# A change to a kernel

A Trainium2 kernel in raw Bass. Each change is traced through the code before it is run; then its result is given, and at the end why.

## The inputs

From the reference program:

~~~python
D_MODEL = 1024
BATCH = 1
SEQ = 1024
DEPTH = 1
DEC_BATCH = 1
DEC_SEQ = 64
PAST_LEN = 512
CHUNK = 64
HEAD_DIM = 64
WINDOW = 128
BAND_CHUNKS = WINDOW // CHUNK
N_HEADS_A = 8
N_KV_A = 2
GROUP_A = N_HEADS_A // N_KV_A
N_HEADS_B = 8
N_BUCKETS = 32
MAX_DISTANCE = 128
Q_BLOCK = 128
D_FF = 2816
PLE_DIM = 256
EPS = 1e-6
NEG = -1e30
A_WIDTH = N_HEADS_A * HEAD_DIM
B_WIDTH = N_HEADS_B * HEAD_DIM
IN_WIDTHS = (A_WIDTH, N_KV_A * HEAD_DIM, N_KV_A * HEAD_DIM, B_WIDTH, B_WIDTH, B_WIDTH, N_HEADS_B)
IN_WIDTH = sum(IN_WIDTHS)
kernel_name = 'chunk_streaming_swa_fox_hybrid_step'
~~~

The reference program's inputs, by name, type and shape:

~~~text
x_prompt: float32 [1, 1024, 1024]
x_sample: float32 [1, 64, 1024]
cache_a_k: float32 [1, 1, 128, 2, 64]
cache_a_v: float32 [1, 1, 128, 2, 64]
cache_b_k: float32 [1, 1, 512, 8, 64]
cache_b_v: float32 [1, 1, 512, 8, 64]
cache_b_logf: float32 [1, 1, 512, 8]
p_prompt: float32 [1, 1, 1024, 256]
p_sample: float32 [1, 1, 64, 256]
ffn1_norm: float32 [1, 1024]
ffn1_w_in: float32 [1, 1024, 5632]
ffn1_w_out: float32 [1, 2816, 1024]
mix_norm: float32 [1, 1024]
w_in: float32 [1, 1024, 2312]
b_forget: float32 [1, 8]
q_norm_a: float32 [1, 64]
k_norm_a: float32 [1, 64]
q_norm_b: float32 [1, 64]
k_norm_b: float32 [1, 64]
sink_a: float32 [1, 8]
rel_bias: float32 [32, 8]
w_branch_a: float32 [1, 512, 1024]
w_branch_b: float32 [1, 512, 1024]
w_branch_gate: float32 [1, 1024, 2048]
w_out: float32 [1, 1024, 1024]
ffn2_norm: float32 [1, 1024]
ffn2_w_in: float32 [1, 1024, 5632]
ffn2_w_out: float32 [1, 2816, 1024]
ple_norm: float32 [1, 1024]
w_ple_gate: float32 [1, 1024, 1024]
w_ple_proj: float32 [1, 256, 1024]
~~~

## The kernel

This version passes the check below. Parts that the changes do not touch are left out, as marked.

~~~python
from contextlib import ExitStack
import itertools
import math
import numpy as np
import concourse.bass as bass
from concourse import mybir
F32 = mybir.dt.float32
F32R = mybir.dt.float32r
ALU = mybir.AluOpType
ACT = mybir.ActivationFunctionType
AX = mybir.AxisListType
P = 128
D_MODEL, D_FF, PLE_DIM = 1024, 2816, 256
SEQ, DEC, PAST, WINDOW = 1024, 64, 512, 128
TOK = SEQ + DEC
# ... lines 16 to 19 left out
KD = D_MODEL // P
CH = [(0, 364), (364, 364), (728, 360)]
# ... lines 22 to 30 left out
W_RING = 3
WARM_UP = 14
FINAL_SPLITS = {0: 1, 12: 2, 18: 3}
STAT_STEPS = {2: (0, 1), 3: (2,)}
U_FFN = FF_GROUPS * 6
E_GROUP = 4 * NCH + 8 * NCH
E_FFN = FF_GROUPS * E_GROUP
U_MIX = 3 + PAIRS + 3 * PAIRS
E_MIX = 2 * NCH
U_MERGE, S_MERGE, E_MERGE = 8 * 4, 6 * 4, 4 * (2 * 4 * NCH + 8 * NCH)
FFN1 = dict(u=0, s=0, e=0)
MIX = dict(u=U_FFN, s=U_FFN, e=E_FFN)
MERGE = dict(u=MIX["u"] + U_MIX, s=MIX["s"] + U_MIX, e=MIX["e"] + E_MIX - 2 * NCH)
FFN2 = dict(u=MERGE["u"] + U_MERGE, s=MERGE["s"] + S_MERGE, e=MERGE["e"] + E_MERGE)
PLE = dict(u=FFN2["u"] + U_FFN, s=FFN2["s"] + U_FFN, e=FFN2["e"] + E_FFN)
N_UNITS = PLE["u"] + 10
H_FFN = FF_GROUPS * 2 * NCH
H_MERGE = KD * NCH
MIX_UNITS = [("ka", 0, 1), ("va", 0, 2), ("qa", 0, 3), ("f", 0, 0), ("qa", 1, 4), ("qa", 2, 5), ("kb", 0, 8),
             ("qa", 3, 6), ("qb", 0, 7), ("vb", 0, 9)]
for _p in range(1, PAIRS):
    MIX_UNITS += [("qb", _p, 7 + 3 * _p), ("kb", _p, 8 + 3 * _p), ("vb", _p, 9 + 3 * _p)]
# ... lines 53 to 58 stand in the diff
        for bs in ((0, 1), (2, 3), (4, 5), (6, 7), (QB,)):
            parts, values = [], []
            for i, b in enumerate(bs):
                at = 256 * i
                if b == QB:
                    keys = [("cache", 0, WINDOW, 0), ("new", SEQ, DEC, WINDOW)]
                    vals = [("cache", 0, P, 0), ("new", QB, DEC, P)]
                elif b == 0:
                    keys, vals = [("new", 0, P, 0)], [("new", 0, P, 0)]
                else:
                    keys = [("new", (b - 1) * P, 2 * P, at)]
                    vals = [("new", b - 1, P, at), ("new", b, P, at + P)]
                parts.append(dict(b=b, at=at, width=sum(k[2] for k in keys), keys=keys, bias0=P if b == 0 else 0,
                                  ocol=0 if b == QB else (b % 4) * P))
                values += [(i, v, n == 0, n == len(vals) - 1) for n, v in enumerate(vals)]
            items.append(dict(branch="a", pair=t, tile=t, rows=DEC if bs[0] == QB else P, parts=parts, values=values,
                              opens=bs[0] in (0, 4, QB), first=True, last=True, diagonal=False,
                              out={3: (0, 512), 7: (512, 512), QB: (SEQ, DEC)}.get(bs[-1])))
    for p in range(PAIRS):
        for b in (7, 6, 5, 4, 3, 2, 1, 0, QB):
            total = KEYS_S if b == QB else (b + 1) * P
            for k0 in range(0, total, 512):
# ... lines 81 to 83 left out
                n_blocks, last = (w + P - 1) // P, k0 + w == total
                values = [(0, ("cache", j, P, j * P) if cache else ("new", QB if b == QB else k0 // P + j, min(w, P), j * P),
                           k0 == j == 0, last and j == n_blocks - 1) for j in range(n_blocks)]
                part = dict(b=b, at=0, width=w, keys=[(src, col, w, 0)], f0=k0, ocol=0 if b == QB else (b % 4) * P)
                items.append(dict(branch="b", pair=p, tile=PAIRS + p, rows=DEC if b == QB else P, parts=[part],
                                  values=values, opens=b in (7, 3, QB) and k0 == 0, first=k0 == 0, last=last,
                                  diagonal=last, total=total,
                                  out={4: (512, 512), 0: (0, 512), QB: (SEQ, DEC)}.get(b) if last else None))
# ... lines 92 to 102 left out
ROUNDS = list(itertools.accumulate(it["last"] for it in ITEMS))
MASKS = list(itertools.accumulate(it["branch"] == "b" and it["diagonal"] for it in ITEMS))
N_EVACS = EVACS[-1]
def take_table():
    done, total = [], 0
    for slot in range(N_SLOTS):
        if slot < DENSE:
            goal = PRODUCTS * (slot + 1)
        elif slot < DENSE + FIRST_B:
            goal = PRODUCTS * DENSE + 6 * NCH * PRODUCTS * (slot - DENSE + 1) // FIRST_B
        else:
            per, n = 3 * NCH * PRODUCTS, min(slot - DENSE - FIRST_B + 1, 3 * ITEMS_B)
            goal = PRODUCTS * DENSE + 6 * NCH * PRODUCTS + per * n // ITEMS_B
            gates = min(max(slot - DENSE - FIRST_B + 1 - 3 * ITEMS_B, 0), ITEMS_B)
            goal += 2 * NCH * PRODUCTS * gates // ITEMS_B
# ... lines 118 to 120 left out
N_CHUNKS = NCH * (len(MIX_UNITS) - 2)
assert TAKEN[-1] == N_CHUNKS * PRODUCTS
def slot_of(product):
    return next(slot for slot in range(N_SLOTS) if TAKEN[slot] > product)
CHUNK_END = [slot_of((x + 1) * PRODUCTS - 1) for x in range(N_CHUNKS)]
CHUNKS_AT = {slot: [x for x in range(N_CHUNKS) if CHUNK_END[x] == slot] for slot in range(N_SLOTS)}
UNIT_START = {n: slot_of(NCH * (n - 2) * PRODUCTS) for n in range(2, len(MIX_UNITS))}
UNIT_END = {n: CHUNK_END[NCH * (n - 2) + NCH - 1] for n in range(2, len(MIX_UNITS))}
def stat_table():
    uses, normed, slot = {}, [], -1
    def use(ready, what):
        nonlocal slot
        slot = max(ready, slot + 1)
# ... lines 134 to 140 left out
    for n, (kind, pair, _) in enumerate(MIX_UNITS):
        if n >= 2 and kind[0] in "qk":
            for c in range(NCH):
                sums(n, c, CHUNK_END[NCH * (n - 2) + c] + 1)
        if kind[0] == "v" and n >= 2 or n == 2:
# ... lines 146 to 150 left out
ST_AT, NORMED, TURNED = stat_table()
# ... lines 152 to 155 left out
def norm_needed(g):
    it = ITEMS[g]
    need = 0
    for part in it["parts"]:
        q_end = min(part["b"] * P + it["rows"], TOK)
        k_end = max([col + width for src, col, width, _ in part["keys"] if src == "new"], default=0)
        for kind, end in (("q" + it["branch"], q_end), ("k" + it["branch"], k_end)):
            n = UNIT_OF[kind, 0 if kind == "ka" else it["pair"]]
# ... lines 164 to 176 left out
Q_SIDE = {n: pair % 2 for n, (kind, pair, _) in enumerate(MIX_UNITS) if kind[0] == "q"}
K_SIDE = {n: 0 if kind == "ka" else 1 - pair % 2 for n, (kind, pair, _) in enumerate(MIX_UNITS) if kind[0] == "k"}
V_SIDE = {n: 1 if kind == "va" else pair % 2 for n, (kind, pair, _) in enumerate(MIX_UNITS) if kind[0] == "v"}
for _n, _side in Q_SIDE.items():
    if _n > 2 and (MIX_UNITS[_n][0], MIX_UNITS[_n][1]) != ("qa", 1):
        _kind, _pair, _ = MIX_UNITS[_n]
# ... lines 183 to 185 left out
class At:
    def __init__(self, base, step=0, i=0):
        self.base, self.step, self.i = base, step, i
    def __add__(self, k):
        return At(self.base + k, self.step, self.i)
    def __sub__(self, k):
        return self + (-k)
    def times(self, k):
        return At(self.base * k, self.step * k, self.i)
    def over(self, k):
        assert self.step % k == 0
        return At(self.base // k, self.step // k, self.i)
    def mod(self, k):
        assert self.step % k == 0
        return self.base % k
    @property
    def v(self):
        return self.base + self.i * self.step if self.step else self.base
def build(nc, x_t, w_units, gains, head_gains, b_forget, sinks, rel_table, constants,
          cache_ak, cache_av, cache_bk, cache_bv, cache_logf, ple_t,
          y_out, ka_out, va_out, kb_out, vb_out, logf_out):
    with ExitStack() as ctx:
        def sem(name):
            return ctx.enter_context(nc.semaphore(name))
# ... lines 210 to 215 left out
        def tensor(name, shape, at=None, dt=F32):
            n = 4 * int(np.prod(shape[1:]))
            if at is None:
                at = place(n)
            return nc.alloc_sbuf_tensor_at(name, list(shape), dt, offset=at), (at + n + 31) // 32 * 32
        x_at = place(4 * KD * TOK)
        x, _ = tensor("x", [P, KD, TOK], x_at)
        h_hi, _ = tensor("h_hi", [P, KD, TOK], dt=F32R)
        h_lo, _ = tensor("h_lo", [P, KD, TOK], dt=F32R)
        w_at = place(4 * W_RING * 1024)
        w_raw, _ = tensor("w_raw", [P, W_RING, 1024], w_at)
        w_lo, _ = tensor("w_lo", [P, W_RING, 1024], w_at, F32R)
        w_hi, _ = tensor("w_hi", [P, W_RING, 1024], dt=F32R)
        hid_at = place(4 * 4 * TOK)
        hid0_hi, hid_next = tensor("hid0_hi", [P, 2, TOK], hid_at, F32R)
        hid0_lo, _ = tensor("hid0_lo", [P, 2, TOK], hid_next, F32R)
        pre_at = place(4 * 2 * TOK)
        pre, pre_next = tensor("pre", [P, TOK], pre_at)
        sig, _ = tensor("sig", [P, TOK], pre_next)
        up_at = place(4 * 4 * CW)
        up, nxt = tensor("up", [P, 2, CW], up_at)
        prod, _ = tensor("prod", [P, 2, CW], nxt)
        o_at = place(4 * 8 * TOK)
        hid1_hi, nxt = tensor("hid1_hi", [P, 2, TOK], o_at, F32R)
        hid1_lo, nxt = tensor("hid1_lo", [P, 2, TOK], nxt, F32R)
        sumsq, nxt = tensor("sumsq", [P, TOK], nxt)
        ple_raw, _ = tensor("ple_raw", [P, 2, TOK], nxt)
        ple_gate, _ = tensor("ple_gate", [P, 4, TOK], o_at)
        onehot, nxt1 = tensor("onehot", [N_BUCKETS, REL], o_at)
        table, nxt1 = tensor("table", [N_BUCKETS, 8], nxt1)
        table_rel, nxt1 = tensor("table_rel", [8, REL], nxt1)
        o_tile = [o_at + 4 * TOK * k for k in range(8)]
        f_cum, nxt = tensor("f_cum", [8, FROW], o_tile[1])
# ... lines 249 to 254 stand in the diff
        o_t, _ = tensor("o_t", [P, 8, TOK], o_at)
        square_at = place(4 * 6 * CW)
        square, root_at = tensor("square", [P, 3, CW], square_at)
        root, nxt = tensor("root", [P, TOK], root_at)
        assert nxt <= square_at + 4 * 6 * CW
        head_sq, _ = tensor("head_sq", [P, 2, CW], square_at)
        y, nxt = tensor("y", [P, 2, CW], square_at + 4 * 2 * CW)
        y_sq, _ = tensor("y_sq", [P, 2, CW], square_at + 4 * 4 * CW)
        rstd, _ = tensor("rstd", [P, TOK])
        consts, _ = tensor("consts", [P, 3 * P])
        ones, _ = tensor("ones", [P, P])
        gain, _ = tensor("gain", [P, 4 * KD])
        head_gain, _ = tensor("head_gain", [P, 4])
        eps, _ = tensor("eps", [P, 1])
        b_f, _ = tensor("b_f", [8, 1])
        eps_root, _ = tensor("eps_root", [P, 1])
        f_off, _ = tensor("f_off", [8, 1])
        sink, _ = tensor("sink", [P, PAIRS, 4])
        neg_sink, _ = tensor("neg_sink", [P, PAIRS, 4])
        neg_top, _ = tensor("neg_top", [P, 4, 4])
        row_sum, _ = tensor("row_sum", [P, 4, 4])
        sink_exp, _ = tensor("sink_exp", [P, 4, 4])
        row_inv, _ = tensor("row_inv", [P, 4, 4])
# ... lines 278 to 285 left out
        squares, _ = tensor("squares", [P, 3, TOK], hid_at)
        q0, nxt = tensor("q0", [P, TOK], hid_at)
        k0, nxt = tensor("k0", [P, TOK], nxt)
        k1, nxt = tensor("k1", [P, TOK], nxt)
# ... lines 290 to 296 left out
        v_t, nxt = tensor("v_t", [P, TOK], up_at)
        v_samp0, nxt = tensor("v_samp0", [DEC, P], nxt)
        assert nxt <= up_at + 4 * 4 * CW
        q_side, k_side = (q0, q1), (k0, k1)
# ... lines 301 to 304 left out
        x_saved_dram = nc.dram_tensor("x_saved", [KD, P, TOK], F32, kind="Internal").ap()
        f_dram = nc.dram_tensor("f_cumulative", [8, FROW], F32, kind="Internal").ap()
        rel_dram = nc.dram_tensor("rel_by_position", [8, REL], F32, kind="Internal").ap()
        rows_dram = nc.dram_tensor("rel_rows", [8, P, REL], F32, kind="Internal").ap()
# ... lines 309 to 314 left out
        w_in = [sem(f"w_in{k}") for k in range(W_RING)]
        w_hi_done = sem("w_hi_done")
        w_lo_done = sem("w_lo_done")
# ... lines 318 to 322 left out
        h_hi_done = sem("h_hi_done")
        h_lo_done = sem("h_lo_done")
        stat_full = sem("stat_full")
        root_done = sem("root_done")
        rstd_done = sem("rstd_done")
        sig_done = sem("sig_done")
        gated = sem("gated")
        prod_done = sem("prod_done")
        hid_hi_done = sem("hid_hi_done")
        hid_lo_done = sem("hid_lo_done")
        table_full = sem("table_full")
        table_done = sem("table_done")
        table_out = sem("table_out")
        pr_full = sem("pr_full")
        pr_free = sem("pr_free")
        head_sq_done = sem("head_sq_done")
        head_sum_full = sem("head_sum_full")
        y_ready = sem("y_ready")
        head_sum_read = sem("head_sum_read")
        refined = sem("refined")
        normed = sem("normed")
# ... lines 344 to 349 stand in the diff
        bias_saved = sem("bias_saved")
        bias_in = [sem("bias_in0"), sem("bias_in1")]
        sink_in = sem("sink_in")
        bias_ready = sem("bias_ready")
        acache_in = sem("acache_in")
        bk_in = sem("bk_in")
        bv_in = sem("bv_in")
        fkeys_in = sem("fkeys_in")
        fsamp_in = sem("fsamp_in")
        kv_out = sem("kv_out")
        x_saved = sem("x_saved_done")
        x_back = sem("x_back")
        score_full = sem("score_full")
        score_read = sem("score_read")
        mask_done = sem("mask_done")
        neg_sink_done = sem("neg_sink_done")
        sink_sum = sem("sink_sum")
        exp_done = sem("exp_done")
        den_done = sem("den_done")
        inv_done = sem("inv_done")
        probs_done = sem("probs_done")
# ... lines 371 to 382 left out
        def load_unit(sp, u):
            if u.base >= W_RING:
                sp.wait_ge(w_used, (u - (W_RING - 1)).v)
                plain_wait(sp)
            slot, at = u.mod(W_RING), u.base
            if MIX["u"] <= at < MERGE["u"]:
                at = MIX["u"] + MIX_UNITS[at - MIX["u"]][2]
            src = w_units[bass.ds(u.v, 1), :, :] if u.step else w_units[at:at + 1, :, :]
            sp.dma_start(w_raw[:, slot, :], src.rearrange("a p n -> (a p) n")).then_inc(w_in[slot], 16)
        def landed(u):
            return ((u - u.mod(W_RING)).over(W_RING) + 1).times(16).v
        def split_hi(act, u, s):
            slot = u.mod(W_RING)
            act.wait_ge(w_in[slot], landed(u))
            act.activation(w_hi[:, slot, :], w_raw[:, slot, :], ACT.Copy).then_inc(w_hi_done, 1)
        def split_lo(dve, u, s):
            slot = u.mod(W_RING)
            dve.wait_ge(w_hi_done, (s + 1).v)
            dve.tensor_tensor(w_lo[:, slot, :], w_raw[:, slot, :], w_hi[:, slot, :].bitcast(F32),
                              ALU.subtract).then_inc(w_lo_done, 1)
# ... lines 403 to 420 left out
        def _(pe):
            def three(out, w_cols, u, hi, lo, first, last, then=None):
                slot = u.mod(W_RING)
                for n, (w, m) in enumerate(((w_hi, hi), (w_hi, lo), (w_lo, hi))):
                    mm = pe.matmul(out, w[:, slot, w_cols], m, start=first and n == 0, stop=last and n == 2)
# ... lines 426 to 431 left out
            def unit(u, s, e):
                pe.wait_ge(w_lo_done, (s + 1).v)
                then = w_used
                for c, (c0, n) in enumerate(CH):
                    free_bank(e + c)
                    for k in range(KD):
                        mm = three(psum[:, (e + c).mod(BANKS), 0:n], slice(k * P, (k + 1) * P), u,
                                   h_hi[:, k, c0:c0 + n], h_lo[:, k, c0:c0 + n], k == 0, k == KD - 1, then)
                        then = None
                    mm.then_inc(psum_full, 1)
            def unit_pair(u, s, e, norm):
                for k in range(KD):
# ... lines 444 to 448 left out
                    for j in range(2):
                        if k == 0:
                            pe.wait_ge(w_lo_done, (s + j + 1).v)
# ... lines 452 to 455 left out
                        for c, (c0, n) in enumerate(CH):
# ... lines 457 to 459 left out
                            mm = three(psum[:, ev.mod(BANKS), 0:n], slice(k * P, (k + 1) * P), u + j,
                                       h_hi[:, k, c0:c0 + n], h_lo[:, k, c0:c0 + n], k == 0, k == KD - 1, then)
# ... lines 462 to 466 left out
            def unit_out(u, s, e, rows, h_count=None):
                pe.wait_ge(w_lo_done, (s + 1).v)
                hi, lo = rows
                then = w_used
                for m in range(4):
                    for c, (c0, n) in enumerate(CH):
# ... lines 473 to 476 left out
                        for k in range(2):
                            mm = three(psum[:, ev.mod(BANKS), 0:n], slice(k * 512 + m * P, k * 512 + (m + 1) * P),
                                       u, hi[:, k, c0:c0 + n], lo[:, k, c0:c0 + n], k == 0, k == 1, then)
# ... lines 480 to 510 left out
                    unit(c["u"] + 1, c["s"] + 1, c["e"] + NCH)
                else:
                    unit_pair(c["u"], c["s"], c["e"], norm)
                for n in (2, 3):
                    unit(c["u"] + n, c["s"] + n, c["e"] + n * NCH)
            def group_output(u, s, e, q, par):
                for n in range(2):
                    unit_out(u + n, s + n, e + n * 4 * NCH, hid[par], q if n == 0 else None)
            def ffn(stage, norm, h0):
                u, s, e = At(stage["u"]), At(stage["s"]), At(stage["e"])
                group_hidden(0, dict(u=u, s=s, e=e), norm)
                with pe.Fori(0, (FF_GROUPS - 1) // 2) as i:
                    u, s, e = At(stage["u"] + 4, 12, i), At(stage["s"] + 4, 12, i), At(stage["e"] + 12, 2 * E_GROUP, i)
                    q = At(h0, 12, i)
                    for par in range(2):
                        group_hidden(1, dict(u=u + 6 * par, s=s + 6 * par, e=e + E_GROUP * par))
                        group_output(u + 6 * par + 4, s + 6 * par + 4, e + E_GROUP * par + 12, q + 6 * par, par)
                u, s, e = At(stage["u"] + U_FFN - 2), At(stage["s"] + U_FFN - 2), At(stage["e"] + E_FFN - 24)
                group_output(u, s, e, At(h0 + H_FFN - 6), 0)
            def unit_products(q0, q1):
                for q in range(q0, q1):
                    x, j = divmod(q, PRODUCTS)
# ... lines 533 to 551 stand in the diff
                rows = it["rows"]
                n_q = UNIT_OF["q" + it["branch"], it["pair"]]
                n_k = UNIT_OF["k" + it["branch"], 0 if it["branch"] == "a" else it["pair"]]
                q, k = q_side[Q_SIDE[n_q]], k_side[K_SIDE[n_k]]
                cache = ak_t if it["branch"] == "a" else bk_t
                if need:
                    pe.wait_ge(normed, need)
                if g == 0:
                    pe.wait_ge(psum_free, MIX["e"] + 5)
                else:
                    pe.wait_ge(score_read, 2 * g)
                if any(src == "cache" for part in it["parts"] for src, *_ in part["keys"]):
                    if it["branch"] == "a":
                        pe.wait_ge(acache_in, 32)
                    else:
                        pe.wait_ge(bk_in, 16 * (it["pair"] + 1))
                for i, part in enumerate(it["parts"]):
                    for n, (src, col, width, at) in enumerate(part["keys"]):
                        for h in range(2):
                            hb = HD * h
                            keys = (cache if src == "cache" else k)[hb:hb + HD, col:col + width]
                            mm = pe.matmul(psum[0:rows, SC[h], at:at + width],
# ... lines 574 to 576 left out
            def turns(g):
                it = ITEMS[g]
                rows = it["rows"]
                pe.wait_ge(probs_done, ROUNDS[g] if it["last"] else ROUNDS[g] + 1)
                if g == 0:
                    pe.wait_ge(psum_free, MIX["e"] + 6)
# ... lines 583 to 585 left out
                for h in range(2):
                    for j, (_, (_, _, width, at), _, _) in enumerate(it["values"]):
                        cols = probs[0:rows, h, g % 4, at:at + width]
                        out = psum[0:width, TB[h], j * P:j * P + rows]
                        if width == P:
# ... lines 591 to 594 left out
            def values_product(g, thirds):
# ... lines 596 to 605 left out
                for j, (i, (src, b, width, _), first, last) in enumerate(it["values"]):
                    col = it["parts"][i]["ocol"]
                    for h in range(2):
# ... lines 609 to 613 left out
                        mm = pe.matmul(psum[hb:hb + HD, PV, col:col + rows], vals[0:width, hb:hb + HD],
                                       probs_t[0:width, h, j * P:j * P + rows], start=first, stop=last)
                mm.then_inc(pv_done, 1)
            def sums_bank_free(slot):
                before = max((k for k in ST_AT if k < slot), default=None)
                if before is None:
                    pe.wait_ge(psum_free, MIX["e"] + 3)
# ... lines 621 to 630 left out
            def turned_values(slot, v, group):
                sums_bank_free(slot)
                if v == 1:
                    pe.wait_ge(psum_free, MIX["e"] + 6)
                else:
                    pe.wait_ge(pr_free, NCH * (v - 1))
                if group < 2:
                    for j in range(4):
                        b = 4 * group + j
                        mm = pe.transpose(psum[:, ST, j * P:(j + 1) * P], v_t[:, b * P:(b + 1) * P], ident)
                else:
                    mm = pe.matmul(psum[0:DEC, ST, 0:P], v_t[:, SEQ:TOK], ident, start=True, stop=True)
# ... lines 643 to 671 left out
            u, s, e = At(MIX["u"]), At(MIX["s"]), At(MIX["e"])
# ... lines 673 to 679 left out
            def merge_tile(u, s, e, gates=True):
# ... lines 681 to 683 left out
                then, slot = w_used, (u + 2).mod(W_RING)
                pe.wait_ge(w_in[slot], landed(u + 2))
                for c, (c0, n) in enumerate(CH):
                    for br in range(2):
                        ev = e + 6 + 2 * c + br
                        free_bank(ev)
                        for k in range(4):
                            mm = pe.matmul(psum[:, ev.mod(BANKS), 0:n],
# ... lines 692 to 718 left out
        def _(act):
            def hidden_hi(q, par, tile):
                for c, (c0, n) in enumerate(CH):
                    act.wait_ge(prod_done, (q + c + 1).v)
                    act.activation(hid[par][0][:, tile, c0:c0 + n], prod[:, (q + c).mod(2), 0:n],
                                   ACT.Copy).then_inc(hid_hi_done, 1)
            def scaled_hi(norm, m, c):
                c0, w = CH[c]
                act.activation(h_hi[:, m, c0:c0 + w], x[:, m, c0:c0 + w], ACT.Copy,
# ... lines 728 to 736 left out
            def roots(norm):
                for c, (c0, n) in enumerate(CH):
                    act.wait_ge(stat_full, NCH * norm + c + 1)
                    act.activation(root[:, c0:c0 + n], psum[:, 6 + c % 2, 0:n], ACT.Sqrt, bias=eps[:],
                                   scale=1.0 / D_MODEL).then_inc(root_done, 1)
# ... lines 742 to 782 left out
            def values_by_token(z):
                v, group = TURNED[z]
                before = 0 if v == 1 else UNIT_OF["vb", 0] if v == UNIT_OF["vb", 0] else 1
                if before == 1:
                    act.wait_ge(pv_done, FIRST_B + ITEMS_B * (MIX_UNITS[v][1] - 1))
# ... lines 788 to 794 left out
            def head_square(r):
                n, c = NORMED[r]
                c0, width = CH[c]
                if n == 0:
                    act.wait_ge(psum_free, MIX["e"] + c + 1)
# ... lines 800 to 803 left out
                act.activation(head_sq[:, r % 2, 0:width], normed_tile(r)[:, c0:c0 + width],
                               ACT.Square).then_inc(head_sq_done, 1)
            def head_root(r):
                width = CH[NORMED[r][1]][1]
                part, part_sq = y[:, r % 2, 0:width], y_sq[:, r % 2, 0:width]
# ... lines 809 to 811 left out
                act.activation(part, psum[:, ST, 0:width], ACT.Ln, bias=eps[:], scale=1.0 / HD).then_inc(y_ready, 1)
# ... lines 813 to 816 left out
            def exponents(g):
# ... lines 818 to 820 left out
                for _, part, h, col in head_parts(it):
                    if it["branch"] == "a":
                        cols = probs[0:rows, h, ring, part["at"]:part["at"] + part["width"]]
# ... lines 824 to 834 left out
            def outputs(g):
                it = ITEMS[g]
                if it["out"]:
                    col, width = it["out"]
                    act.wait_ge(pv_done, g + 1)
                    act.activation(o_t[:, it["tile"], col:col + width], psum[:, PV, 0:width], ACT.Copy).then_inc(o_done, 1)
            def log_forget():
                act.wait_ge(f_step, 1)
                act.activation(f_abs[:], f_pre[:], ACT.Abs).then_inc(f_act, 1)
# ... lines 844 to 849 left out
            def mix():
                act.preload_act_table_set("natural_log_exp_and_others")
                for slot in range(N_SLOTS):
# ... lines 853 to 859 left out
                    if slot in ITEM_AT and ITEMS[ITEM_AT[slot]]["last"]:
# ... lines 861 to 865 left out
                    for n in range(3, len(MIX_UNITS)):
                        if UNIT_START[n - 1] == slot:
                            split_hi(act, At(MIX["u"] + n), At(MIX["s"] + n))
# ... lines 869 to 875 left out
            act.dma_start(b_f[:], b_forget).then_inc(consts_in, 16)
            split_hi(act, At(0), At(0))
            act.wait_ge(gain_in, 16)
            for m in range(KD):
                act.wait_ge(x_in[m], 16)
                act.activation(h_hi[:, m, :], x[:, m, :], ACT.Copy, scale=gain[:, m:m + 1]).then_inc(h_hi_done, NCH)
# ... lines 882 to 895 left out
            u, s, e = At(MIX["u"]), At(MIX["s"]), At(MIX["e"])
# ... lines 897 to 899 left out
            def merge_group(g, last):
                u, s, e = At(MERGE["u"] + 8 * g), At(MERGE["s"] + 6 * g), At(MERGE["e"] + 48 * g)
                q, sg = At(H_FFN + 6 * g), At(H_FFN + 12 * g)
                for tile in range(2):
# ... lines 904 to 907 left out
                    for j, buf in enumerate((q0, k1) if early else (pre, sig)):
# ... lines 909 to 916 left out
                if last:
# ... lines 918 to 948 left out
        def _(dve):
            def scaled_lo(norm, m, c):
                c0, w = CH[c]
                dve.scalar_tensor_tensor(h_lo[:, m, c0:c0 + w], x[:, m, c0:c0 + w],
                                         gain[:, norm * KD + m:norm * KD + m + 1],
                                         h_hi[:, m, c0:c0 + w].bitcast(F32), ALU.mult,
# ... lines 955 to 964 left out
            def read_scaled(out, e, c, norm=None):
# ... lines 966 to 970 left out
                dve.tensor_tensor(out, psum[0:rows, e.mod(BANKS), 0:n], rstd[0:rows, c0:c0 + n],
                                  ALU.mult).then_inc(psum_free, 1)
            def hidden_lo(q, par, tile, c):
                c0, n = CH[c]
                dve.wait_ge(hid_hi_done, (q + c + 1).v)
                dve.tensor_tensor(hid[par][1][:, tile, c0:c0 + n], prod[:, (q + c).mod(2), 0:n],
                                  hid[par][0][:, tile, c0:c0 + n].bitcast(F32), ALU.subtract).then_inc(hid_lo_done, 1)
            def group_hidden(u, s, e, q, ga, par, norm=None):
                for tile in range(2):
# ... lines 980 to 987 left out
                    for c, (c0, n) in enumerate(CH):
                        dve.wait_ge(sig_done, (ga["sg"] + 3 * tile + c + 1).v)
# ... lines 990 to 993 left out
                    for c, (c0, n) in enumerate(CH):
                        read_scaled(up[:, c % 2, 0:n], et + 3 + c, c)
                        dve.wait_ge(psum_free, (et + 3 + c + 1).v)
                        dve.wait_ge(gated, (ga["ga"] + 3 * tile + c + 1).v)
                        dve.tensor_tensor(prod[:, (qt + c).mod(2), 0:n], up[:, c % 2, 0:n], pre[:, c0:c0 + n],
# ... lines 999 to 1002 left out
            def add_out(e, m, c, half):
                c0, n = CH[c]
                dve.wait_ge(psum_full, (e + 1).v)
                dve.scalar_tensor_tensor(x[:, m, c0:c0 + n], psum[:, e.mod(BANKS), 0:n], half, x[:, m, c0:c0 + n],
                                         ALU.mult, ALU.add).then_inc(psum_free, 1)
# ... lines 1008 to 1011 left out
                        k = FINAL_SPLITS[n]
                        split_lo(dve, u + k, s + k)
                    add_out(e + n, n // NCH, n % NCH, half)
                    if n >= 3 and n % 2:
                        norm_lo(norm, done)
                        done += 1
                for n in range(done, 24):
                    norm_lo(norm, n)
            def ffn(stage, norm, h0, g0, sg0):
                u, s, e, q = At(stage["u"]), At(stage["s"]), At(stage["e"]), At(h0)
                group_hidden(u, s, e, q, dict(ga=At(g0), sg=At(sg0)), 0, norm)
                with dve.Fori(0, (FF_GROUPS - 1) // 2) as i:
                    for par in range(2):
                        u, s = At(stage["u"] + 4 + 6 * par, 12, i), At(stage["s"] + 4 + 6 * par, 12, i)
                        e = At(stage["e"] + 12 + E_GROUP * par, 2 * E_GROUP, i)
                        group_hidden(u, s, e, At(h0 + 6 + 6 * par, 12, i),
                                     dict(ga=At(g0 + 6 + 6 * par, 12, i), sg=At(sg0 + 6 + 6 * par, 12, i)), 1 - par)
                        for n in range(24):
                            if n % 12 == 0:
                                split_lo(dve, u + 5 + n // 12, s + 5 + n // 12)
                            add_out(e + 12 + n, n // NCH, n % NCH, 0.5)
                u, s, e = At(stage["u"] + U_FFN - 2), At(stage["s"] + U_FFN - 2), At(stage["e"] + E_FFN - 24)
# ... lines 1034 to 1046 stand in the diff
                if c == 0 and kind == "gb":
                    dve.wait_ge(kv_out, 32 * PAIRS)
                if c == 0 and kind == "kb" and pair:
                    dve.wait_ge(kv_out, 32 * pair)
                if x == NCH + NCH - 1 or n == UNIT_OF["qa", 1]:
                    dve.wait_ge(x_saved, 16 * KD)
                dve.wait_ge(pr_full, x + 1)
                dve.tensor_tensor(unit_tile(n)[0:rows, c0:c0 + width], psum[0:rows, x % 2, 0:width],
                                  rstd[0:rows, c0:c0 + width], ALU.mult).then_inc(pr_free, 1)
            def head_norm(r):
                n, c = NORMED[r]
                c0, width = CH[c]
                kind = MIX_UNITS[n][0]
                dst = unit_tile(n)[:, c0:c0 + width]
                part, part_sq = y[:, r % 2, 0:width], y_sq[:, r % 2, 0:width]
                g = {"qa": 0, "ka": 1, "qb": 2, "kb": 3}[kind]
                dve.wait_ge(y_ready, 3 * r + 3)
                dve.scalar_tensor_tensor(part_sq, psum[:, ST, 0:width], HD * EPS, part_sq, ALU.add,
                                         ALU.mult).then_inc(head_sum_read, 1)
                dve.wait_ge(head_sum_read, r + 1)
                dve.scalar_tensor_tensor(part, part_sq, -3.0 * HD, part, ALU.add, ALU.mult).then_inc(refined, 1)
# ... lines 1068 to 1070 left out
            def scores(g):
# ... lines 1072 to 1087 left out
                for i, part, h, col in head_parts(it):
                    width, at = part["width"], part["at"]
                    if i == 0:
                        dve.wait_ge(score_full, 2 * g + h + 1)
                    if it["branch"] == "a":
                        added = bias[0:rows, pair % 2, h, part["bias0"]:part["bias0"] + width]
                        start = neg_sink[0:rows, pair, col:col + 1]
                    else:
                        f = f_samp if part["b"] == QB else f_keys
                        added = f[0:rows, h, part["f0"]:part["f0"] + width]
                        start = -NEG if it["first"] else neg_top[0:rows, ring - 1, col:col + 1]
                    op = dve.tensor_tensor_reduce(probs[0:rows, h, ring, at:at + width], psum[0:rows, SC[h], at:at + width],
                                                  added, 1.0, start, ALU.add, ALU.min, neg_top[0:rows, ring, col:col + 1])
                    if i == len(it["parts"]) - 1:
                        op.then_inc(score_read, 1)
                if it["branch"] == "a":
                    n = 2 * len(it["parts"])
                    dve.wait_ge(score_read, 2 * g + 2)
                    dve.tensor_tensor(sink_exp[0:rows, ring, 0:n], sink[0:rows, pair, 0:n], neg_top[0:rows, ring, 0:n],
                                      ALU.add).then_inc(sink_sum, 1)
            def weights(g):
# ... lines 1109 to 1114 left out
                if a:
                    dve.tensor_tensor(total, total, sink_exp[0:rows, ring, 0:n], ALU.add).then_inc(den_done, 1)
# ... lines 1117 to 1119 left out
                for _, part, h, col in head_parts(it):
                    if a:
                        cols = probs[0:rows, h, ring, part["at"]:part["at"] + part["width"]]
                    else:
                        first = ring if it["first"] else ring - 1
                        cols = probs[0:rows, h, first:ring + 1, :].rearrange("p a n -> p (a n)")[:, 0:it["total"]]
                    op = dve.tensor_scalar(cols, cols, row_inv[0:rows, ring, col:col + 1], None, ALU.mult)
                op.then_inc(probs_done, 1)
            def log_forget():
                dve.wait_ge(f_act, 3)
                dve.wait_ge(f_step, 2)
                dve.scalar_tensor_tensor(f_abs[:], f_pre[:], 0.0, f_abs[:], ALU.min, ALU.subtract).then_inc(f_step, 1)
                dve.wait_ge(f_step, 3)
                dve.wait_ge(cumlog_in, 16)
                dve.tensor_copy(f_cum[:, FROW - DEC:FROW], f_abs[:, SEQ:TOK]).then_inc(f_step, 1)
                dve.wait_ge(f_step, 4)
                dve.tensor_tensor_scan(f_cum[:, 0:SEQ], ones_row[:], f_abs[:, 0:SEQ], 0.0, ALU.mult, ALU.add)
                dve.tensor_tensor_scan(f_cum[:, SEQ:FROW], ones_row[:, 0:KEYS_S], f_cum[:, SEQ:FROW], 0.0,
                                       ALU.mult, ALU.add).then_inc(f_step, 1)
                dve.wait_ge(f_step, 5)
                dve.tensor_copy(f_off[:], f_cum[:, SEQ + PAST - 1:SEQ + PAST]).then_inc(f_step, 1)
# ... lines 1141 to 1146 stand in the diff
                    read_scaled(k0[:, c0:c0 + n], e + c, c, 1)
                for c, (c0, n) in enumerate(CH):
                    read_scaled(v_t[:, c0:c0 + n], e + NCH + c, c)
                dve.memset(ones_row[:], 1.0)
                dve.wait_ge(sink_in, 32)
                dve.tensor_scalar(neg_sink[:], sink[:], -1.0, None, ALU.mult).then_inc(neg_sink_done, 1)
                for slot in range(N_SLOTS):
                    before = ST_AT.get(slot - 1)
                    if before and before[0] == "sums":
                        head_norm(before[1])
                    if slot in ITEM_AT:
                        scores(ITEM_AT[slot])
# ... lines 1159 to 1171 stand in the diff
            dve.memset(eps[:], EPS).then_inc(set_up, 1)
            split_lo(dve, At(0), At(0))
            for m in range(KD):
                dve.wait_ge(h_hi_done, NCH * (m + 1))
                dve.scalar_tensor_tensor(h_lo[:, m, :], x[:, m, :], gain[:, m:m + 1], h_hi[:, m, :].bitcast(F32),
                                         ALU.mult, ALU.subtract).then_inc(h_lo_done, NCH)
                if m == 0:
                    split_lo(dve, At(1), At(1))
                elif m < KD - 1:
                    dve.wait_ge(square_done, m + 1)
                    before = squares[:, 0, :] if m == 1 else sumsq[:]
                    if m > 1:
                        dve.wait_ge(sumsq_done, m)
                    dve.tensor_tensor(sumsq[:], before, squares[:, m % 3, :],
                                      ALU.add).then_inc(sumsq_done, 2 if m == 1 else 1)
            dve.wait_ge(consts_in, 16 * 5)
            for g, scale in enumerate((HD ** -0.5, -1.0, HD ** -0.5, -1.0)):
                op = dve.tensor_scalar(head_gain[:, g:g + 1], head_gain[:, g:g + 1], scale / (2 * HD), None, ALU.mult)
            op.then_inc(set_up, 1)
            ffn(FFN1, 0, 0, 0, 0)
            u, s, e = At(MIX["u"]), At(MIX["s"]), At(MIX["e"])
            split_lo(dve, u + 2, s + 2)
            mix(e)
            def merge_group(g, last):
                u, s, e = At(MERGE["u"] + 8 * g), At(MERGE["s"] + 6 * g), At(MERGE["e"] + 48 * g)
                q, sg = At(H_FFN + 6 * g), At(H_FFN + 12 * g)
                for tile in range(2):
                    ut, st, et, qt = u + 3 * tile, s + 2 * tile, e + 12 * tile, q + 3 * tile
                    early = g == tile == 0
                    gate_a, gate_b = (q0, k1) if early else (pre, sig)
# ... lines 1202 to 1208 left out
                    for c, (c0, n) in enumerate(CH):
                        for br, buf in enumerate((gate_a, gate_b)):
# ... lines 1211 to 1215 left out
                            dve.tensor_tensor(buf[:, c0:c0 + n], psum[:, ev.mod(BANKS), 0:n], buf[:, c0:c0 + n],
                                              ALU.mult).then_inc(psum_free, 1)
                        dve.wait_ge(psum_free, (ev + 1).v)
                        dve.tensor_tensor(prod[:, (qt + c).mod(2), 0:n], gate_a[:, c0:c0 + n], gate_b[:, c0:c0 + n],
                                          ALU.add).then_inc(prod_done, 1)
# ... lines 1221 to 1223 left out
                if last:
# ... lines 1225 to 1237 left out
            for half in range(2):
# ... lines 1239 to 1254 left out
                for m in range(4):
                    for c, (c0, n) in enumerate(CH):
# ... lines 1257 to 1259 left out
                        dve.tensor_tensor(gate, psum[:, e.mod(BANKS), 0:n], gate, ALU.mult).then_inc(psum_free, 1)
                        dve.wait_ge(psum_free, (e + 1).v)
                        dve.tensor_tensor(x[:, 4 * half + m, c0:c0 + n], x[:, 4 * half + m, c0:c0 + n], gate,
                                          ALU.add).then_inc(y_done, 1)
# ... lines 1264 to 1266 left out
        def _(pool):
            def norm_sums(norm):
                for n in range(24):
# ... lines 1270 to 1275 left out
                    else:
                        pool.wait_ge(sumsq_done, sumsq_count(norm) + n - 2)
                        pool.tensor_tensor(sumsq[:, c0:c0 + w], sumsq[:, c0:c0 + w], square[:, n % 3, 0:w],
                                           ALU.add).then_inc(sumsq_done, 1)
# ... lines 1280 to 1288 left out
            for g, it in enumerate(ITEMS):
                if it["branch"] == "b" and it["diagonal"]:
# ... lines 1291 to 1300 left out
                    for h in range(2):
# ... lines 1302 to 1305 left out
                        pool.tensor_tensor(part[:, h, :], part[:, h, :], tri[0:rows, 0:rows], ALU.add).then_inc(mask_done, 1)
# ... lines 1307 to 1309 left out
        def _(sp):
# ... lines 1311 to 1329 left out
            u = At(MIX["u"])
# ... lines 1331 to 1334 left out
            def load_decay(p, tile, col, width, sem_in):
                src = f_dram[2 * p:2 * p + 2, :]
                src = bass.AP(tensor=src.tensor, offset=src.offset + col, ap=[[0, P], [FROW, 2], [1, width]])
# ... lines 1338 to 1348 left out
            sp.wait_ge(psum_full, MIX["e"])
# ... lines 1350 to 1365 left out
            for slot in range(N_SLOTS):
                if slot == 0:
                    sp.wait_ge(psum_free, MIX["e"] + E_MIX)
                    sp.dma_start(va_out, v_t[:]).then_inc(kv_out, 16)
# ... lines 1370 to 1372 left out
                if slot == DENSE + 2:
                    sp.wait_ge(f_step, 4)
                    sp.dma_start(logf_out, f_abs[:]).then_inc(f_out, 16)
                    sp.wait_ge(f_step, 7)
# ... lines 1377 to 1381 left out
                for n in range(2, len(MIX_UNITS)):
                    if UNIT_END[n] == slot:
                        load_unit(sp, u + n + 3)
                    kind, p, _ = MIX_UNITS[n]
                    if kind == "vb" and UNIT_END[n] == slot:
                        sp.wait_ge(pr_free, NCH * (n - 1))
                        sp.dma_start(vb_out[p, :, :], v_t[:]).then_inc(kv_out, 16)
                    if kind == "kb" and SUMS_SLOT[NORM_OF[n, NCH - 1]] + 1 == slot:
# ... lines 1390 to 1424 left out
def buckets():
    rel = np.arange(-(2 * P - 1), P + 1)
    half = N_BUCKETS // 2
    exact = half // 2
    n = np.abs(rel)
    ratio = np.log(np.maximum(n, 1).astype(np.float32) / np.float32(exact)) / np.float32(math.log(MAX_DISTANCE / exact))
    large = np.minimum(exact + (ratio * np.float32(half - exact)).astype(np.int32), half - 1)
    return np.where(rel > 0, half, 0) + np.where(n < exact, n, large)
def shape_constants():
    out = np.zeros((P, 3 * P + REL), np.float32)
    out[:, 0:P] = np.eye(P)
    out[:, P:2 * P] = np.where(np.arange(P)[None, :] > np.arange(P)[:, None], -NEG, 0.0)
    out[:, 2 * P:3 * P] = np.arange(P)[None, :] // HD == np.arange(P)[:, None] // HD
    out[:N_BUCKETS, 3 * P:] = buckets()[None, :] == np.arange(N_BUCKETS)[:, None]
    return out
def columns(w, c0):
    return w[:, c0:c0 + P].reshape(KD, P, P).transpose(1, 0, 2).reshape(P, 1024)
def row_pair(w, r0, half):
    return w[r0:r0 + 2 * P, 512 * half:512 * half + 512].reshape(2, P, 512).transpose(1, 0, 2).reshape(P, 1024)
def ffn_units(w_in, w_out):
    def hidden(g):
        return [columns(w_in, c) for t in (2 * g, 2 * g + 1) for c in (t * P, D_FF + t * P)]
    def output(g):
        return [row_pair(w_out, 2 * P * g, half) for half in range(2)]
    units = hidden(0)
    for g in range(FF_GROUPS - 1):
        units += hidden(g + 1) + output(g)
    return units + output(FF_GROUPS - 1)
def weight_units(a):
    w_in = a["w_in"][0]
# ... lines 1455 to 1461 stand in the diff
        units += [columns(w, p * P) for w in (qb, kb, vb)]
    wa = a["w_branch_a"][0].reshape(8, HD, D_MODEL)[order].reshape(512, D_MODEL)
    both = np.concatenate([wa, a["w_branch_b"][0]])
    wg, wo = a["w_branch_gate"][0], a["w_out"][0]
    for g in range(4):
        for m in (2 * g, 2 * g + 1):
            units += [columns(wg, m * P), columns(wg, D_MODEL + m * P), columns(both, m * P)]
        units += [row_pair(wo, 2 * P * g, half) for half in range(2)]
    units += ffn_units(a["ffn2_w_in"][0], a["ffn2_w_out"][0])
    wp, wq = a["w_ple_gate"][0], a["w_ple_proj"][0]
    for half in range(2):
        units += [columns(wp, m * P) for m in range(4 * half, 4 * half + 4)] + [row_pair(wq, 0, half)]
    return np.stack(units)
def kernel(**inputs):
    import concourse.bacc as bacc
    from concourse.bass_utils import run_bass_kernel_spmd
    a = {k: np.asarray(v) for k, v in inputs.items()}
    order = [h for t in range(4) for h in (t, t + 4)]
    def rows_t(prompt, sample):
        both = np.concatenate([prompt, sample])
        return both.T.reshape(-1, P, TOK)
    arrays = {
        "x_t": rows_t(a["x_prompt"][0], a["x_sample"][0]),
        "w_units": weight_units(a),
        "gains": np.concatenate([a[k][0].reshape(KD, P).T for k in ("ffn1_norm", "mix_norm", "ffn2_norm", "ple_norm")], axis=1),
        "head_gains": np.stack([np.tile(a[k][0], 2) for k in ("q_norm_a", "k_norm_a", "q_norm_b", "k_norm_b")], axis=1),
# ... lines 1488 to 1501 left out
    arrays = {k: np.ascontiguousarray(v) for k, v in arrays.items()}
    aps = {k: nc.dram_tensor(k, v.shape, mybir.dt.from_np(v.dtype), kind="ExternalInput").ap() for k, v in arrays.items()}
    aps.update({k: nc.dram_tensor(k, shape, F32, kind="ExternalOutput").ap() for k, shape in outs.items()})
    build(nc, **aps)
    got = run_bass_kernel_spmd(nc, [arrays], core_ids=[0]).results[0]
    y = got["y_out"].reshape(D_MODEL, TOK).T
# ... lines 1508 to 1514 left out
    return tuple(np.ascontiguousarray(o) for o in out)
~~~

## The check

Each version is built for the chip and then run in the instruction-level simulator with its race detector on. The run must end, and the outputs must be finite and agree with the reference within bounds. A version can fail by a data race, a semaphore race, a deadlock, NaN or inf, wrong values, a read of memory that it has not written, or a refusal by the build. The simulator fills memory that was never written with NaN and refuses most reads of bytes that still belong to an earlier tile.

## Change 1, to the kernel above

~~~diff
--- before.py
+++ after.py
@@ -53,6 +53,7 @@
 MIX_UNITS += [("ga", 0, U_MIX), ("gb", 0, U_MIX + 1)]
 UNIT_OF = {(kind, pair): n for n, (kind, pair, _) in enumerate(MIX_UNITS)}
 PRODUCTS = 3 * KD
+F_LOW = 32
 def attention_items():
     items = []
     for t in range(PAIRS):
@@ -249,6 +250,7 @@
         ones_row, nxt = tensor("ones_row", [8, SEQ], nxt)
         assert nxt <= o_tile[4]
         bias, _ = tensor("bias", [P, 2, 2, 2 * P], o_tile[5])
+        f_parts, _ = tensor("f_parts", [P, TOK], o_tile[6])
         f_pre, _ = tensor("f_pre", [8, TOK], o_tile[6])
         f_abs, _ = tensor("f_abs", [8, TOK], o_tile[7])
         v_tok0, _ = tensor("v_tok0", [P, QB, P], o_tile[7])
@@ -344,6 +346,7 @@
         values_full = sem("values_full")
         values_done = sem("values_done")
         f_step = sem("f_step")
+        f_beside = sem("f_beside")
         f_act = sem("f_act")
         f_out = sem("f_out")
         f_saved = sem("f_saved")
@@ -533,19 +536,25 @@
                     n, c = 2 + x // NCH, x % NCH
                     c0, width = CH[c]
                     k, way = divmod(j, 3)
+                    both = MIX_UNITS[n][0] == "f"
+                    if both and way == 2:
+                        continue
+                    last = j == PRODUCTS - (2 if both else 1)
                     u = At(MIX["u"] + n)
                     slot = u.mod(W_RING)
                     if c == j == 0:
                         pe.wait_ge(w_lo_done, MIX["s"] + n + 1)
+                        if both:
+                            pe.wait_ge(f_beside, 1)
                     if j == 0 and x >= 2:
                         pe.wait_ge(pr_free, x - 1)
                     elif j == 0:
                         pe.wait_ge(psum_free, MIX["e"] + x + 1)
                     mm = pe.matmul(psum[:, x % 2, 0:width], (w_hi, w_hi, w_lo)[way][:, slot, k * P:(k + 1) * P],
-                                   (h_hi, h_lo, h_hi)[way][:, k, c0:c0 + width], start=j == 0, stop=j == PRODUCTS - 1)
+                                   (h_hi, h_lo, h_hi)[way][:, k, c0:c0 + width], start=j == 0, stop=last)
                     if c == j == 0:
                         mm.then_inc(w_used, 1)
-                    if j == PRODUCTS - 1:
+                    if last:
                         mm.then_inc(pr_full, 1)
             def scores(g, need):
                 it = ITEMS[g]
@@ -1034,13 +1043,13 @@
                 final_out(u, s, e, norm + 1, 0.5)
             def unit_tile(n):
                 kind = MIX_UNITS[n][0]
-                return v_t if kind[0] == "v" else {"f": f_pre, "ga": q0, "gb": k1}[kind] if kind[0] in "fg" else \
+                return v_t if kind[0] == "v" else {"f": f_parts, "ga": q0, "gb": k1}[kind] if kind[0] in "fg" else \
                     q_side[Q_SIDE[n]] if n in Q_SIDE else k_side[K_SIDE[n]]
             def read_chunk(x):
                 n, c = 2 + x // NCH, x % NCH
                 kind, pair, _ = MIX_UNITS[n]
                 c0, width = CH[c]
-                rows = 8 if kind == "f" else P
+                rows = F_LOW + 8 if kind == "f" else P
                 if c == 0 and kind == "vb":
                     dve.wait_ge(values_full, 3 * (pair + 1))
                     dve.wait_ge(kv_out, 32 * (pair + 1))
@@ -1141,6 +1150,11 @@
                 dve.wait_ge(f_step, 6)
                 dve.tensor_scalar(f_cum[:, SEQ:FROW], f_cum[:, SEQ:FROW], f_off[:, 0:1], None,
                                   ALU.subtract).then_inc(f_step, 1)
+            def f_low_beside(n):
+                slot = At(MIX["u"] + n).mod(W_RING)
+                hi, lo = (w[:, slot, :].rearrange("p (k n) -> p k n", n=P)[:, :, F_LOW:F_LOW + 8] for w in (w_hi, w_lo))
+                dve.wait_ge(w_lo_done, MIX["s"] + n + 1)
+                dve.tensor_copy(hi, lo).then_inc(f_beside, 1)
             def mix(e):
                 for c, (c0, n) in enumerate(CH):
                     inverse(1, c)
@@ -1159,13 +1173,16 @@
                     for n in range(3, len(MIX_UNITS)):
                         if UNIT_START[n - 1] == slot - 1:
                             split_lo(dve, At(MIX["u"] + n), At(MIX["s"] + n))
+                            if MIX_UNITS[n][0] == "f":
+                                f_low_beside(n)
                     if slot in ITEM_AT and ITEMS[ITEM_AT[slot]]["last"]:
                         weights(ITEM_AT[slot])
                     for x in CHUNKS_AT[slot]:
                         read_chunk(x)
                     if slot == DENSE - 1:
                         dve.wait_ge(pr_free, 2 * NCH)
-                        dve.tensor_scalar(f_pre[:], f_pre[:], b_f[:, 0:1], None, ALU.add).then_inc(f_step, 2)
+                        dve.scalar_tensor_tensor(f_pre[:], f_pre[:], b_f[:, 0:1], f_parts[F_LOW:F_LOW + 8, :], ALU.add,
+                                                 ALU.add).then_inc(f_step, 2)
                     if slot == DENSE + 1:
                         log_forget()
             dve.memset(ones[:], 1.0).then_inc(set_up, 1)
@@ -1455,7 +1472,7 @@
     qa, ka, va, qb, kb, vb, fb = np.split(w_in, np.cumsum([512, 128, 128, 512, 512, 512]), axis=1)
     order = [h for t in range(4) for h in (t, t + 4)]
     qa = qa.reshape(D_MODEL, 8, HD)[:, order].reshape(D_MODEL, 512)
-    fb = np.pad(fb, ((0, 0), (0, P - 8)))
+    fb = np.pad(np.concatenate([fb, np.zeros((D_MODEL, F_LOW - 8), fb.dtype), fb], axis=1), ((0, 0), (0, P - F_LOW - 8)))
     units = ffn_units(a["ffn1_w_in"][0], a["ffn1_w_out"][0])
     units += [columns(fb, 0), columns(ka, 0), columns(va, 0)] + [columns(qa, t * P) for t in range(PAIRS)]
     for p in range(PAIRS):
~~~

### Trace

1. The diff, hunk by hunk.
- Hunk 1: constant `F_LOW = 32`.
- Hunk 2: SBUF tensor `f_parts` [128, TOK] at `o_tile[6]`, the address of `f_pre` [8, TOK].
- Hunk 3: semaphore `f_beside`.
- Hunk 4: `unit_products` on TensorE skips `way == 2` for kind "f". `stop` and `pr_full` move to `j == 22`, and a wait `f_beside >= 1` comes before the first matmul. PSUM banks `x % 2`.
- Hunk 5: `unit_tile` returns `f_parts` for "f"; `read_chunk` evacuates 40 rows instead of 8.
- Hunk 6: `f_low_beside` copies columns 32..39 of each 128-column block of `w_lo` into `w_hi`, and increments `f_beside`.
- Hunk 7: the call after `split_lo`. The bias add becomes a `scalar_tensor_tensor` with inputs `f_pre[:]`, `b_f[:, 0:1]` and `f_parts[32:40, :]`.
- Hunk 8: the host weight `fb` is laid out as 8 columns, 24 zeros, the same 8 columns, 88 zeros.

2. Indices. "f" is `MIX_UNITS[3]`. `CH` has three entries, so NCH = 3, and PRODUCTS = 3·8 = 24. From `n, c = 2 + x // NCH, x % NCH`, unit 3 is x = 3, 4, 5, on banks 1, 0, 1, with widths 364, 364, 360. The host width is 8 + 24 + 8 + 88 = 128, so `columns(fb, 0)` still reshapes to (8, 128, 128).

3. The product loop. For x = 3: j = 0 is k = 0, way 0, with `start=True`. j = 1 is way 1, and j = 2 is skipped. The last trips are j = 21 (k = 7, way 0), j = 22 (k = 7, way 1) and j = 23 (skipped). Does any wait or increment vanish with the skipped trips? The waits sit at `j == 0`, which is way 0 and is kept. `w_used` is incremented at `c == j == 0`, also kept. `last = j == PRODUCTS - 2` is 22, which is issued, so `pr_full` still rises once per chunk and `dve.wait_ge(pr_full, x + 1)` keeps its counts of 4, 5, 6.

4. The arithmetic. After the copy, columns 0..7 of each block of `w_hi` hold hi and columns 32..39 hold lo. Output rows 0..7 get hi·h_hi + hi·h_lo. Rows 32..39 get lo·h_hi + lo·h_lo. Both are scaled by `rstd`, and their sum has the three old terms plus lo·h_lo, which is a true term of the full product. The copy writes a float32r destination from a float32r source, so lo keeps the precision it had in `w_lo`. The values are sound if the sum can be formed.

5. Ordering of the copy. `split_lo` for unit 3 waits on `w_hi_done`, reads `w_hi` and increments `w_lo_done` to `MIX["s"] + 4`. `f_low_beside` waits `dve.wait_ge(w_lo_done, MIX["s"] + n + 1)`, the same value. So the write of `w_lo`, the read of `w_hi` and ScalarE's write of `w_hi` are all complete before the copy. TensorE reads after `pe.wait_ge(f_beside, 1)`. `f_beside` has one increment and one wait, at value 1, so only one increment can meet it.

6. Is the slot refilled while the copy is pending? `w_raw` and `w_lo` share `w_at`. The slot of unit 3 is next loaded for unit 6, behind `sp.wait_ge(w_used, u - 2)`, which is `MIX["u"] + 4`. That count is reached by the first matmul of unit 3 itself, which raises `w_used` from `MIX["u"] + 3` to `MIX["u"] + 4`. That matmul follows `f_beside`, so the copy is done before the load. The load is placed in program order at `UNIT_END[n] == slot`. The waits that stand before it in the SP loop are partly left out, and for unit 3 TensorE now reads only `w_hi`, not the `w_lo` bytes the load overwrites.

7. Deadlock? The copy waits only on VectorE's own preceding instruction. TensorE already waited for that `split_lo`, so the new edge adds no cycle.

8. Evacuation. `psum[0:40, x % 2, 0:width]` is read after `pr_full`. The matmul writes all 128 partitions of the bank, so rows 8..39 are written. `rstd[0:40]` is read over 128 rows for other units, so it is filled. The output `f_parts[0:40]` has 4·1088 = 4352 bytes per partition, the step of `o_tile`, so it stays inside tile 6. `bias` at `o_tile[5]` takes 4·2·2·256 = 4096 bytes, below 4352, and does not reach it. All three operands start at partition 0 and one input is in PSUM, which is legal for VectorE.

9. Who writes `f_pre` under that name? Before the change `read_chunk` wrote it through `unit_tile`. Now `read_chunk` writes `f_parts`, and the first access under the name `f_pre` is the read in the new `scalar_tensor_tensor`. The bytes of partitions 0..7 are written, and ordered by `dve.wait_ge(pr_free, 2 * NCH)`, which is 6 and covers x = 0..5. The writer's name is `f_parts`, however. The simulator refuses most reads of bytes that belong to another tile, so a refused read is possible here at run time. The kernel aliases many tensors, and the lines that might govern ownership are left out.

10. Legality of the new `scalar_tensor_tensor`. The first input `f_pre[:]` is SBUF starting at partition 0. The pointer scalar `b_f[:, 0:1]` is SBUF starting at partition 0. The second input `f_parts[F_LOW:F_LOW + 8, :]` is SBUF starting at partition 32. May two SBUF inputs of this instruction start at different partitions? The Trainium skill, "VectorE: DVE Perf Modes", states that the compiler back end compares the start partitions of the SBUF inputs of `scalar_tensor_tensor`, the pointer scalar included. It refuses the instruction with NCC_IBIR297 when they differ. The only exemption it gives is a pointer scalar in PSUM, and `b_f` is made by `tensor("b_f", [8, 1])`, in SBUF. The starts are 0, 0 and 32, so they differ. The replaced `tensor_scalar` had one tensor input and a scalar, both at partition 0. The instruction is emitted whenever `slot == DENSE - 1`, so the build for the chip meets it without condition.

11. Neighbours. The same page warns that such an instruction, with two SBUF inputs in different quadrants, can hang with a later VectorE instruction that does not wait on it. The next VectorE instructions belong to slot DENSE, and some of their waits are left out. This would only matter after a successful build.

12. Weighing. Steps 3 to 8 close: the counts, the ordering of the copy and the arithmetic hold. Three points remain. The mismatch of start partitions 0 and 32 in step 10 is fixed in the program text, holds on every schedule, and is met at the build, before anything runs. The read under the name `f_pre` in step 9 is possible but comes only in the simulator. The hang of step 11 would also come only at run time. The forecast is a refusal by the build at the new `scalar_tensor_tensor`.

Verdict before the run: the build refuses it (chance of passing: 8 in 100).

### Result

The version read memory that it had not written, or went out of bounds.

~~~text
RuntimeError: Attempt to read data for sbuf tensor f_pre_73 (id: 30) accessed memory that's potentially conflicting with
  - f_parts_72 (line 221, 
~~~

## Trying a fix

Step 9 found it: `f_pre_73` is read while `f_parts_72` owns the bytes at `o_tile[6]`; the message is cut after line 221. A repair must read `f_parts[0:8, :]`. Copying rows 32 to 39 into idle `f_abs` also removes step 10's unequal input starts, the only other printed slip.

~~~diff
--- before.py
+++ after.py
@@ -1182,5 +1182,7 @@
                     if slot == DENSE - 1:
                         dve.wait_ge(pr_free, 2 * NCH)
-                        dve.scalar_tensor_tensor(f_pre[:], f_pre[:], b_f[:, 0:1], f_parts[F_LOW:F_LOW + 8, :], ALU.add,
+                        dve.tensor_copy(f_abs[:], f_parts[F_LOW:F_LOW + 8, :]).then_inc(f_beside, 1)
+                        dve.wait_ge(f_beside, 2)
+                        dve.scalar_tensor_tensor(f_pre[:], f_parts[0:8, :], b_f[:, 0:1], f_abs[:], ALU.add,
                                                  ALU.add).then_inc(f_step, 2)
                     if slot == DENSE + 1:
~~~

Both reads of the sums now use the writer's name, and `f_pre` takes its bytes only as an output, as `w_lo` does over `w_raw`. The second `f_beside` increment comes after TensorE's wait for 1, through `pr_free`. ScalarE writes `f_abs` only after `f_step`, so no space is added. Left-out users of `o_tile[6]` or `o_tile[7]`, or a fault that the first one hid, remain the risk, and it is modest. Chance of passing: 82 in 100.

The patched version passed the check.

The patched version passed, though it was not run on a chip. The try took `f_abs` to be idle, which rests on left-out lines; the passing run met no conflict there. The refused read is gone. It was not a stale read, since the bytes were the intended ones, so on that fault the new name only satisfies the checker. The equal starts remove the mismatch of steps 10 and 11. "A repair must read `f_parts[0:8, :]`" is too strong: `read_chunk` could write rows 0 to 7 to `f_pre`. VectorE gains a copy and a wait.

## Why change 1 failed

The rule comes from the message and the check: most reads through one tensor of bytes last written through another tensor at that address are refused. Before the change `read_chunk` wrote `f_pre` itself. On a chip the read would find the intended 4352 bytes in each of partitions 0..7, ordered by `dve.wait_ge(pr_free, 2 * NCH)`, so on this fault only the checker objects.

The trace in hindsight. Step 10 went wrong: "so the build for the chip meets it without condition". It assumed that this build applies the back end's NCC_IBIR297 check. The failing version was built and ran until the refused read, with the starts 0, 0 and 32 in place. The rule in the Trainium skill, "VectorE: DVE Perf Modes", still counts against that instruction. The hang that step 11 cites was not tested by that run; in the patched version the addition takes all its inputs from partition 0.

Step 9 held the cause, "The writer's name is `f_parts`, however", but called it "possible" and deferred to lines left out. Hunks 2, 5 and 7 settle it, and step 12 then ranked it second.

Step 6 is partly wrong: the load of unit 6 is placed at `UNIT_END[3]` by `load_unit(sp, u + n + 3)`, and its wait value `MIX["u"] + 4` is right, but "That count is reached by the first matmul of unit 3 itself" very likely does not hold. The same rule would expose other units of the passing kernel, whose later matmuls still read the `w_lo` bytes that the load overwrites. The count likely comes from the first matmul of unit 4; the lines that fix the offset of `w_used` are left out. The conclusion of the step, that the copy is done before the load, stands. The other counts hold.

To carry over. When a change moves a writer to a new tensor that shares bytes with an old one, check every remaining read under the old name: the simulator refuses most such reads unless the bytes read were last written through that name.
